# A change to a kernel

A Trainium2 kernel in Tile. Each change is traced through the code before it is run; then its result is given, and at the end why.

## The inputs

From the reference program:

~~~python
D_MODEL = 1024
BATCH = 1
SEQ = 512
DEPTH = 1
HEAD_DIM = 64
BLOCK = 128
N_META = 16
META_PAD = BLOCK - N_META
WINDOW = 128
ROPE_THETA = 10000.0
RMS_EPS = 1e-6
NEG_INF = -1e30
SWA_Q_HEADS = 16
SWA_KV_HEADS = 4
SWA_GROUP = SWA_Q_HEADS // SWA_KV_HEADS
SWA_WIDTH = SWA_Q_HEADS * HEAD_DIM
DIFF_HEADS = 8
DIFF_V_DIM = 2 * HEAD_DIM
DIFF_WIDTH = DIFF_HEADS * DIFF_V_DIM
D_FF = ((8 * D_MODEL // 3 + 255) // 256) * 256
QA_COLS = SWA_Q_HEADS * HEAD_DIM
KA_COLS = SWA_KV_HEADS * HEAD_DIM
VA_COLS = SWA_KV_HEADS * HEAD_DIM
QB_COLS = DIFF_HEADS * 2 * HEAD_DIM
KB_COLS = DIFF_HEADS * 2 * HEAD_DIM
VB_COLS = DIFF_WIDTH
GATE_COLS = 2 * D_MODEL
IN_COLS = QA_COLS + KA_COLS + VA_COLS + QB_COLS + KB_COLS + VB_COLS + GATE_COLS
kernel_name = "hybrid_swa_sink_diffattn_gated_encoder"
_drawn_inputs = setup_inputs
def setup_inputs(seed: int = 0) -> dict:
    key = jax.random.key(seed)
    ks = jax.random.split(key, 20)
    f32 = jnp.float32
    def nrm(k, shape, scale):
        return jax.random.normal(k, shape, f32) * scale
    def gain(k, shape):
        return 1.0 + 0.02 * jax.random.normal(k, shape, f32)
    return {
        "x": nrm(ks[0], (BATCH, SEQ, D_MODEL), 1.0),
        "meta_tokens": nrm(ks[1], (N_META, D_MODEL), 1.0),
        "pre_mix_gain": gain(ks[2], (DEPTH, D_MODEL)),
        "w_in": nrm(ks[3], (DEPTH, D_MODEL, IN_COLS), D_MODEL ** -0.5),
        "b_gate": nrm(ks[4], (DEPTH, GATE_COLS), 0.1),
        "attn_sink": nrm(ks[5], (DEPTH, SWA_Q_HEADS), 0.5),
        "lambda_q1": nrm(ks[6], (DEPTH, HEAD_DIM), 0.1),
        "lambda_k1": nrm(ks[7], (DEPTH, HEAD_DIM), 0.1),
        "lambda_q2": nrm(ks[8], (DEPTH, HEAD_DIM), 0.1),
        "lambda_k2": nrm(ks[9], (DEPTH, HEAD_DIM), 0.1),
        "diff_subln_gain": gain(ks[10], (DEPTH, DIFF_V_DIM)),
        "w_branch_swa": nrm(ks[11], (DEPTH, SWA_WIDTH, D_MODEL), SWA_WIDTH ** -0.5),
        "w_branch_diff": nrm(ks[12], (DEPTH, DIFF_WIDTH, D_MODEL), DIFF_WIDTH ** -0.5),
        "w_out": nrm(ks[13], (DEPTH, D_MODEL, D_MODEL), D_MODEL ** -0.5),
        "post_mix_gain": gain(ks[14], (DEPTH, D_MODEL)),
        "pre_ffn_gain": gain(ks[15], (DEPTH, D_MODEL)),
        "w_ffn_in": nrm(ks[16], (DEPTH, D_MODEL, 2 * D_FF), D_MODEL ** -0.5),
        "w_ffn_out": nrm(ks[17], (DEPTH, D_FF, D_MODEL), D_FF ** -0.5),
        "post_ffn_gain": gain(ks[18], (DEPTH, D_MODEL)),
    }
def setup_inputs(seed=0):
    import zlib
    import numpy as np
    out = dict(_drawn_inputs(seed))
    spreads = {}
    factors = {'attn_sink': 62.024,
     'lambda_k2': 8.0,
     'diff_subln_gain': 2.922,
     'post_mix_gain': 3.476,
     'pre_ffn_gain': 3.403,
     'post_ffn_gain': 17.949,
     'lambda_q1': 3.443}
    for name, (base, spread) in spreads.items():
        noise = np.random.default_rng([zlib.crc32(name.encode()), seed]).standard_normal(out[name].shape)
        drawn = base * np.exp(spread * noise) if base else spread * noise
        out[name] = __import__('jax').numpy.asarray(drawn.astype(out[name].dtype))
    for name, factor in factors.items():
        out[name] = (out[name] * factor).astype(out[name].dtype)
    return out
~~~

## The kernel

This version passes the check below. Parts that the changes do not touch are left out, as marked.

~~~python
from contextlib import ExitStack
import numpy as np
import concourse.bass as bass
import concourse.tile as tile
from concourse import mybir
F32 = mybir.dt.float32
F32R = mybir.dt.float32r
BF16 = mybir.dt.bfloat16
AF = mybir.ActivationFunctionType
ALU = mybir.AluOpType
AX = mybir.AxisListType
PSUM = bass.MemoryType.PSUM
P = 128
D = 1024
KT = D // P
NTOK = 512
NMETA = 16
EXT = NTOK + NMETA
HALF = EXT // 2
KX = EXT + NMETA
DFF = 2816
NFF = DFF // P
LAMBDA_INIT = 0.8 - 0.6 * 1.0
EPS = 1e-6
class Order:
    def __init__(self):
        self.t = 0.0
        self.flags = {}
        self.pend = []
    def flag(self, name):
        self.flags[name] = self.t
    def after(self, *names, lat=0.0):
        f = self.flags
        return lambda: max([f[n] for n in names], default=0.0) + lat if all(n in f for n in names) else None
    def later(self, delay, cost, fn):
        self.pend.append((self.t + delay, cost, fn))
# ... lines 37 to 74 left out
    def __init__(self, tag=None, mk=None):
        self.tag, self.mk, self.tile, self.slot = tag, mk, None, None
        self.users, self.writers, self.left = [], [], 0
    @property
    def t(self):
        if self.tile is None:
            self.tile = self.mk()
        return self.tile
class Task:
    def __init__(self, n, eng, cost, fn, prio, port, land):
        self.n, self.eng, self.cost, self.fn, self.prio, self.port, self.land = n, eng, cost, fn, prio, port, land
        self.deps, self.alloc, self.bufs, self.done, self.start = set(), [], [], None, None
class Plan:
    SLACK = {-1: 0.0, 0: 0.0, 1: 0.4, 2: 1.5, 3: 2.0, 4: 3.0, 5: 6.0, 6: 8.0, 7: 15.0}
    AFTER = dict(PE=0.22, ACT=0.07, DVE=0.07, POOL=0.12, SP=0.1)
    def __init__(self, tags):
        self.slots = {t: [0.0] * n for t, n in tags.items()}
        self.tasks, self.sigs, self.bufs, self.last = [], {}, [], {}
    def buf(self, tag=None, mk=None):
        b = Buf(tag, mk)
        self.bufs.append(b)
        return b
    def held(self, tag, tile):
        b = self.buf(tag)
        b.tile = tile
        b.slot = self.slots[tag].index(0.0)
        self.slots[tag][b.slot] = None
        return b
    def ready(self, b, t):
        k = Task(-1, "SP", 0.0, None, 0, False, 0.0)
        k.start = k.done = t
        b.writers.append(k)
# ... lines 107 to 133 left out
    def run(self):
# ... lines 135 to 138 left out
        while any(todo.values()):
            best = None
            for e, ks in todo.items():
# ... lines 142 to 168 left out
                if best is None or t < best[0]:
                    best = (t, k)
            assert best is not None, "tasks wait for each other: %s" % [
                (k.n, k.eng, k.fn.__qualname__, [b.tag for b in k.alloc]) for ks in todo.values() for k in ks
                if all(d.done is not None for d in k.deps)]
# ... lines 174 to 192 left out
def encoder(ctx, tc, I, out, dbg=None):
# ... lines 194 to 196 left out
    def dump(name, ap):
        if name in dbg:
            sp.dma_start(out=dbg[name], in_=ap)
    const = ctx.enter_context(tc.tile_pool(name="const", bufs=1))
    wp = ctx.enter_context(tc.tile_pool(name="wp", bufs=3))
    big = ctx.enter_context(tc.tile_pool(name="big", bufs=1))
    def sub_hi(lo, src, hi, eng=None):
        (eng or dve).tensor_tensor(out=lo, in0=src, in1=hi.bitcast(F32), op=ALU.subtract)
    def split(hi, lo, src, scale=None, eng=None):
        if scale is None:
            act.copy(out=hi, in_=src)
            sub_hi(lo, src, hi, eng)
        else:
            act.activation(out=hi, in_=src, func=AF.Copy, scale=scale)
            dve.scalar_tensor_tensor(out=lo, in0=src, scalar=scale, in1=hi.bitcast(F32),
                                     op0=ALU.mult, op1=ALU.subtract)
    nw = [0]
    def load_w(src, k=KT, dst=None):
        raw = wp.tile([P, k, D // k], F32, tag="wr", name="wr", bufs=RB)
        sp.dma_start(out=raw, in_=src.rearrange("p (k c) -> p k c", k=k))
        if dst is None:
            dst = [wp.tile([P, k, D // k], F32R, tag=t, name=t) for t in ("wh", "wl")]
# ... lines 219 to 226 left out
    def mm_t(n):
        return max(0.109, n / 2400.0 + 0.0135)
    def mm3(ps, a, b, first, last, **more):
        ah, al = a
        bh, bl = b
        pe.matmul(out=ps, lhsT=ah, rhs=bh, start=first, stop=False, **more)
        pe.matmul(out=ps, lhsT=ah, rhs=bl, start=False, stop=False, **more)
        pe.matmul(out=ps, lhsT=al, rhs=bh, start=False, stop=last, **more)
    def proj_g(ps, w, x, c0, c1):
        for k in range(KT):
            mm3(ps, (w[0][:, k, :], w[1][:, k, :]), (x[0][:, k, c0:c1], x[1][:, k, c0:c1]),
                k == 0, k == KT - 1)
            yield 3 * mm_t(c1 - c0), 0.0
    def proj(*a):
        for _ in proj_g(*a):
            pass
    def rsqrt_cols(pl, ss, n, scale, tag, extra=None, bufs=1):
        m = ss.shape[1]
        v, h, y, z = (pl.tile([P, m], F32, tag=tag + c, name=tag + c, bufs=bufs) for c in "vhyz")
# ... lines 246 to 258 left out
    ident = const.tile([P, P], F32, name="ident")
    ones = const.tile([P, P], F32R, name="ones")
    vec = const.tile([P, 8 + 16 + 16 + 3], F32, name="vec")
    hb = const.tile([P, 16], F32, name="hb")
    nsink = const.tile([P, 16], F32, name="nsink")
    g08 = const.tile([P, 1], F32, name="g08")
    nlam = const.tile([P, 1], F32, name="nlam")
    qsc = const.tile([P, 1], F32, name="qsc")
    mhalf = const.tile([P, 8], F32, name="mhalf")
    epsc = const.tile([P, 1], F32, name="epsc")
    mgain = vec[:, 0:8]
    low, sign = vec[:, 41:42], vec[:, 42:43]
    zero = const.tile([P, 256], F32, name="zero")
    NB = 8
    LAT = dict(norm=8.32)
    RB = 3
    RT = 5
# ... lines 276 to 278 left out
    zp = ctx.enter_context(tc.tile_pool(name="zp", bufs=1))
    at = tc.tile_pool(name="at", bufs=1)
    atp = at.__enter__()
    rot = atp.tile([P, 3, EXT], F32, name="rot")
    rbc = atp.tile([P, EXT], F32, name="rbc")
    ps = ctx.enter_context(tc.tile_pool(name="ps", bufs=1, space=PSUM))
    swap = tc.tile_pool(name="sa", bufs=2, space=PSUM)
    sap = swap.__enter__()
    sd = []
    def s_one():
        return sap.tile([P, 512], F32, tag="Sw", name="Sw")
    def s_two(name):
        if not sd:
            swap.__exit__(None, None, None)
            sd.append(ctx.enter_context(tc.tile_pool(name="sd", bufs=1, space=PSUM)))
        return sd[0].tile([P, 2, 512], F32, tag="S", name=name)
    def pr_t(n=512):
        t = ps.tile([P, 512], F32, tag="pr", name="pr", bufs=3)
        return t[:, 0:n]
    def tr_t():
        return ps.tile([P, 512], F32, tag="tr", name="tr", bufs=2)
    start = tc.manual_schedule(engines={mybir.EngineType.DVE, mybir.EngineType.Activation, mybir.EngineType.SP})
    start.__enter__()
    warm = atp.tile([P, P], BF16, tag="rt", name="warm", bufs=RT)
    dve.memset(warm, 0.0)
    wps = ps.tile([P, 512], F32, tag="av", name="wps")
    for _ in range(60):
        pe.matmul(out=wps[:, 0:P], lhsT=warm, rhs=warm, start=True, stop=True)
    xh = big.tile([P, KT, EXT], F32R, tag="xh", name="xh")
    xl = big.tile([P, KT, EXT], F32R, tag="xl", name="xl")
    X = (xh, xl)
    xn = big.tile([P, 4, D], F32, tag="t1", name="xn")
    xm = big.tile([NMETA, D], F32, tag="oh", name="xm")
    sp.dma_start(out=vec, in_=I["vec"])
    xr = [zp.tile([P, 2, EXT], F32, tag="kk", name="xr", bufs=4) for _ in range(4)]
    def x_load(k):
        sp.dma_start(out=xr[k // 2][:, k % 2], in_=I["xT"][k])
    def x_split(k):
        r = xr[k // 2][:, k % 2]
        act.activation(out=xh[:, k, :], in_=r, func=AF.Copy, scale=mgain[:, k:k + 1])
        dve.scalar_tensor_tensor(out=xl[:, k, :], in0=r, scalar=mgain[:, k:k + 1],
                                 in1=xh[:, k, :].bitcast(F32), op0=ALU.mult, op1=ALU.subtract)
    def w_half(w, n, h):
        if h == 0:
            w.extend([wp.tile([P, KT, P], F32, tag="wr", name="wr", bufs=RB),
                      wp.tile([P, KT, P], F32R, tag="wh", name="wh"), wp.tile([P, KT, P], F32R, tag="wl", name="wl")])
        ks = slice(h * KT // 2, (h + 1) * KT // 2)
        sp.dma_start(out=w[0][:, ks], in_=I["w_in"][n].rearrange("p (k c) -> p k c", k=KT)[:, ks])
        split(w[1][:, ks], w[2][:, ks], w[0][:, ks])
# ... lines 328 to 339 left out
    wV = load_w(I["w_in"][2], dst=[atp.tile([P, KT, P], F32R, tag="p", name="wV", bufs=2) for _ in range(2)])
# ... lines 341 to 351 left out
    onesf = atp.tile([P, P], F32, tag="rt", name="onesf", bufs=RT)
# ... lines 353 to 366 left out
    ss = const.tile([P, 5], F32, name="ss")
    pool.memset(ss, 1.0)
    for t in range(5):
        src, n = (xn[:, t], P) if t < 4 else (xm, NMETA)
        jk = atp.tile([P, D], BF16, tag="rt", name="jk", bufs=RT)
# ... lines 372 to 376 left out
    kraw = [atp.tile([P, EXT], F32, tag="q", name="kraw", bufs=8) for _ in range(2)]
# ... lines 378 to 382 left out
    rps = ps.tile([P, 512], F32, tag="av", name="rps")
    for t in range(4):
        rb = atp.tile([P, P], F32, tag="rt", name="rb", bufs=RT)
        dve.tensor_copy(out=rb, in_=rst[:, t:t + 1].broadcast_to([P, P]))
        pe.transpose(out=rps[:, t * P:(t + 1) * P], in_=rb, identity=ident)
    rb = atp.tile([P, P], F32, tag="rt", name="rb", bufs=RT)
# ... lines 389 to 395 left out
    lt = atp.tile([P, 4, 64], F32, tag="rt", name="lt", bufs=RT)
    sp.dma_start(out=lt, in_=I["lam"])
    lj = atp.tile([P, 2, 64], F32, tag="rt", name="lj", bufs=RT)
    ls = const.tile([P, 2], F32, name="ls")
# ... lines 400 to 405 left out
    bd1 = atp.tile([P, 512], F32R, tag="rt", name="bdm", bufs=RT)
    for c in range(2):
        pool.tensor_copy(out=bd1[:, c * 256:(c + 1) * 256], in_=zero)
    mk1 = atp.tile([P, 416], F32, tag="rt", name="mk1", bufs=RT)
    mk2 = atp.tile([P, 400], F32, tag="rt", name="mk2", bufs=RT)
# ... lines 411 to 416 left out
    def sb(tag, shape, dt, name, n, pool_=None):
        return buf(tag, lambda: (pool_ or atp).tile(shape, dt, tag=tag, name=name, bufs=n))
    def bank(tag, n, name):
        return buf(tag, lambda: ps.tile([P, 512], F32, tag=tag, name=name, bufs=n))
# ... lines 421 to 434 left out
    def products(w, x, xb, c0, c1, dep=()):
        wh, wl = w
        pb = bank("pr", 3, "pr")
        for k in range(KT):
            T("PE", 3 * mm_t(c1 - c0),
              lambda k=k: mm3(pb.t[:, 0:c1 - c0], (wh.t[:, k, :], wl.t[:, k, :]),
                              (x[0][:, k, c0:c1], x[1][:, k, c0:c1]), k == 0, k == KT - 1),
              r=[wh, wl] + xb, w=[pb], dep=dep, prio=20 + nfill[0])
        return pb
    def rope_t(hl, pa, pb, c0, n, p0, o0, scale, more=False):
        ta = sb("ta", [P, 2, HALF], F32, "ta", 2)
        tb = sb("tb", [P, 2, HALF], F32, "tb", 1)
        m = 2 * n / 528.0
        def half(t, src, i):
            dve.tensor_tensor(out=t.t[:, :, 0:n], in0=src.t[:, p0:p0 + n].unsqueeze(1).broadcast_to([P, 2, n]),
                              in1=rot[:, i:i + 2, c0:c0 + n], op=ALU.mult)
        def low(o, n):
            dve.scalar_tensor_tensor(out=hl.t[:, :, 1, o:o + n], in0=ta.t[:, :, 0:n], scalar=scale,
                                     in1=hl.t[:, :, 0, o:o + n].bitcast(F32), op0=ALU.mult, op1=ALU.subtract)
        def high(o, n):
            act.activation(out=hl.t[:, :, 0, o:o + n], in_=ta.t[:, :, 0:n], func=AF.Copy, scale=scale)
# ... lines 456 to 460 left out
        parts = [(o0, n, m)] + [(EXT, NMETA, 0.06)] * more
# ... lines 462 to 465 left out
    def move(out, in_, r, w, dep=(), land=2.7):
        return T("SP", 0.6, lambda: sp.dma_start(out=out().bitcast(F32), in_=in_().bitcast(F32)), r=r, w=w, dep=dep,
                 prio=2, land=land)
    X_ = []
    w3 = [pl.held(t, x) for t, x in zip(("wh", "wl"), wV2)]
    def v_scaled(pv):
        vt = sb("vt", [P, EXT], F32, "VT", 1)
        for h in range(2):
            cs = slice(h * HALF, (h + 1) * HALF)
            T("DVE", 0.43, lambda h=h, cs=cs: dve.tensor_tensor(out=vt.t[:, cs], in0=pv[h].t[:, 0:HALF], in1=rbc[:, cs],
                                                               op=ALU.mult), r=[pv[h]], w=[vt], prio=4)
        return vt
# ... lines 478 to 488 left out
        def blocks():
            for b in range(4):
                pe.transpose(out=tr.t[:, b * P:(b + 1) * P], in_=vt.t[:, NMETA + b * P:NMETA + (b + 1) * P],
                             identity=ident)
        T("PE", 0.44, blocks, r=[vt], w=[tr], dep=dep, prio=8)
        return tr, tm
    def split_t(hi, lo, src, r, wh_, wl_, ca=0.59, cd=0.69, prio=1, chain=None):
        T("ACT", ca, lambda: act.copy(out=hi(), in_=src()), r=r, w=[wh_], prio=prio, chain=chain)
        T("DVE", cd, lambda: sub_hi(lo(), src(), hi()), r=r + [wh_], w=[wl_], prio=prio)
    VS, VM = [], []
# ... lines 499 to 507 left out
        T("DVE", 0.3, lambda: dve.scalar_tensor_tensor(out=m.t[:, :, 1, :], in0=msrc(), scalar=sign,
                                                       in1=m.t[:, :, 0, :].bitcast(F32), op0=ALU.mult, op1=ALU.subtract),
          r=[tm, m], w=[m], prio=2)
        VS.append(t)
        VM.append(m)
    oh = big.tile([P, KT, NTOK], F32R, tag="oh", name="oh")
    ol = big.tile([P, KT, NTOK], F32R, tag="ol", name="ol")
    OH = [buf() for _ in range(16)]
    Sw2 = [s_one(), s_one()]
    S0 = pl.held("S", Sw2)
    aTm = atp.tile([P, 512], F32R, tag="am", name="aTm")
    for c in range(2):
        act.copy(out=aTm[:, c * 256:(c + 1) * 256], in_=zero)
    AM = buf()
    BD = [AM, pl.held("rt", bd1)]
    MK = [pl.held("rt", t) for t in (mk1, mk2)]
    PV = [pl.held("tr", t) for t in pV]
    for b in MK:
        pl.ready(b, 5.0)
    ROT = buf()
    T("DVE", 1.84, lambda: dve.tensor_tensor(out=rot, in0=rot, in1=rbc.unsqueeze(1).broadcast_to([P, 3, EXT]),
                                             op=ALU.mult), w=[ROT], prio=5)
    KB = []
    KR = [buf(None, lambda t=t: t) for t in kraw]
    hk = sb("hl", [P, 2, 2, KX], F32R, "hl", 1, zp)
    for s in range(2):
        rope_t(hk, KR[0], KR[1], s * HALF, HALF, s * HALF, s * HALF, 1.0, more=(s == 0))
    for g in range(4):
        K = sb("kk", [P, 2, KX], F32R, "KK", 4, zp)
# ... lines 537 to 540 left out
    BLK = [
# ... lines 542 to 546 left out
    QS, PT, HH = {}, {}, {}
    Ssteps, Ttr = {}, {}
    def small(shape, name):
        b = buf(None, lambda: atp.tile([P] + shape, F32, tag=name, name=name, bufs=4))
        return b
# ... lines 552 to 556 left out
        hl = sb("hl", [P, 2, 2, KX], F32R, "hl", 1, zp)
# ... lines 558 to 566 left out
    def s_swa(u):
# ... lines 568 to 572 left out
        ph = [buf() for _ in range(4)]
# ... lines 574 to 578 left out
        for hh in range(4):
            h = 4 * g + hh
            S = buf("Sh")
            def prod(hh=hh, S=S):
                for x in range(2):
                    pe.matmul(out=Sw2[S.slot][:, 0:nk], lhsT=QS[g][hh].t[:, i * P:(i + 1) * P],
                              rhs=KB[g].t[:, x, r0:r1], start=(x == 0), stop=(x == 1))
            Ssteps[u].append(T("PE", 0.08 + 2 * mm_t(nk), prod, r=[QS[g][hh], KB[g]], w=[S], keep=[S0], prio=1))
            T("DVE", 0.21 + 0.5 * c, lambda hh=hh, S=S, h=h: dve.tensor_tensor_reduce(
                out=pt.t[:, hh, 0:nk], in0=Sw2[S.slot][:, 0:nk], in1=mask, scale=1.0, scalar=nsink[:, h:h + 1],
                op0=ALU.add, op1=ALU.min, accum_out=nm.t[:, hh:hh + 1]),
              r=[S, MK[0], MK[1]], w=[ph[hh]], keep=[pt, S0], prio=0)
# ... lines 591 to 601 left out
    def t_swa(u):
        g, i = divmod(u, 4)
        blocks = BLK[i][2]
        pt, ph = PT[u], HH[u]
        O = bank("av", 1, "O")
# ... lines 607 to 620 left out
                T("DVE", 0.24, lambda rs=rs, cs=cs: dve.scalar_tensor_tensor(
                    out=bd[rs, cs], in0=tm.t[rs, 0:P], scalar=low[rs], in1=w.t[rs].bitcast(F32), op0=ALU.mult,
                    op1=ALU.subtract), r=[tm, w], w=[D_], prio=1)
# ... lines 624 to 626 left out
            def trans(o=o, tr=tr):
                for hh in range(4):
                    pe.transpose(out=tr.t[:, hh * P:(hh + 1) * P], in_=pt.t[:, hh, o:o + P], identity=ident)
# ... lines 630 to 647 left out
            T("DVE", 0.42, lambda r=r, rs=rs: dve.tensor_tensor(out=ot.t[rs, 1], in0=Ov()[0:64, :, r, :], in1=ot.t[rs, 0],
                                                                op=ALU.add), r=[O, tb_[r]], w=[ot], prio=-1)
# ... lines 650 to 652 left out
    T1 = [buf() for _ in range(KT)]
    t1 = big.tile([P, KT, NTOK], F32, tag="t1", name="t1")
    tanhs = []
    def gate(j):
        pg = products(weights(I["w_in"][36 + j]), X, X_, NMETA, EXT)
        T("DVE", 0.69, lambda: dve.tensor_tensor(out=t1[:, j, :], in0=pg.t, in1=rbc[:, NMETA:EXT], op=ALU.mult),
          r=[pg], w=[T1[j]], prio=4)
        tanhs.append(T("ACT", 0.73, lambda: act.activation(out=t1[:, j, :], in_=t1[:, j, :], func=AF.Tanh, scale=0.5,
                                                           bias=hb[:, j:j + 1]), w=[T1[j]], prio=7))
    heads = {}
    def qk(h):
        hd = heads.setdefault(h, {})
        early = heads[h - 2]["S"][2:3] if h >= 2 else Ssteps[6 + 7 * h][-1:]
        late = heads[h - 2]["S"][3:4] if h >= 2 else Ssteps[7 + 7 * h][-1:]
        wa, wb = weights(I["w_in"][12 + 3 * h], early), weights(I["w_in"][13 + 3 * h], early)
        hl = sb("hl", [P, 2, 2, KX], F32R, "hl", 1, zp)
# ... lines 669 to 673 left out
        for c in range(2):
            K = sb("kk", [P, 2, EXT], F32R, "Kd", 4, zp)
            Q = sb("q", [P, EXT], F32R, "Qd", 8)
# ... lines 677 to 687 left out
    def vd(h):
        hd = heads.setdefault(h, {})
        early = heads[h - 2]["Av"][0:1] if h >= 2 else Ssteps[6 + 8 * h][-1:]
# ... lines 691 to 694 left out
        V = sb("v", [P, 2, 4, P], F32R, "Vd", 2)
# ... lines 696 to 700 left out
        T("DVE", 0.22, lambda: dve.tensor_copy(out=m.t[64:80], in_=m.t[0:16]), r=[m], w=[m], prio=2)
        hd["V"], hd["m"] = V, m
    def s_diff(h):
        hd = heads[h]
        Q, K = hd["Q"], hd["K"]
# ... lines 706 to 708 left out
        A = [buf() for _ in range(4)]
        nm, den, rc = (small([2, 4], n) for n in ("nm", "den", "rc"))
        hd["S"] = []
        for c in range(2):
            for i in range(4):
                S = buf("S", lambda: s_two("Sd"))
                def prod(c=c, i=i, S=S):
                    for s in range(2):
                        for x in range(2):
                            pe.matmul(out=S.t[:, s, 0:HALF], lhsT=Q[c].t[:, i * P:(i + 1) * P],
                                      rhs=K[c].t[:, x, s * HALF:(s + 1) * HALF], start=(x == 0), stop=(x == 1))
# ... lines 720 to 722 left out
                T("DVE", 0.71, lambda S=S, c=c, one=one: dve.tensor_reduce(
                    out=nm.t[:, c, one], in_=S.t[:, :, 0:HALF], axis=AX.XY, op=ALU.min), r=[S], w=[], sig=("n", h, c, i),
                  prio=0)
# ... lines 726 to 735 left out
                    T("DVE", 0.16, lambda one=one: dve.tensor_tensor(out=rc.t[:, 1, one], in0=rc.t[:, 1, one], in1=nlam,
                                                                    op=ALU.mult), on=[("r", h, c, i)],
                      sig=("m", h, i), prio=0, port=True)
                    T("DVE", 0.77, lambda p=p, i=i, one=one: dve.scalar_tensor_tensor(
                        out=a[i](), in0=p(), scalar=rc.t[:, 1, one], in1=a[i](), op0=ALU.mult, op1=ALU.add),
                      r=pw, w=[A[i]], keep=[pp[0] if i == 3 else pa], on=[("m", h, i)], prio=0, port=True)
        hd["a"], hd["A"], hd["keep"] = a, A, [pa, pp[0]]
    lnx, dd, results, B1 = [], [], [], []
    def t_diff(h):
        hd = heads[h]
        a, A, V, m = hd["a"], hd["A"], hd["V"], hd["m"]
        O = bank("av", 1, "Od")
# ... lines 748 to 752 left out
            def trans(o=o, kk=kk, tr=tr):
                for i in range(4):
                    pe.transpose(out=tr.t[0:kk, i * P:(i + 1) * P], in_=a[i]()[:, o:o + kk], identity=ident)
# ... lines 756 to 764 left out
            def high(kb=kb, ah=ah):
                for x in range(2):
                    pe.matmul(out=O.t, lhsT=V.t[:, x, kb], rhs=ah.t, start=(kb == 0 and x == 0), stop=False)
# ... lines 768 to 777 left out
        def sums():
            pe.matmul(out=mp.t, lhsT=ones, rhs=sh.t, start=True, stop=False)
            pe.matmul(out=mp.t, lhsT=ones, rhs=sl.t, start=False, stop=True)
# ... lines 781 to 789 left out
        T("DVE", 0.69, lambda: dve.scalar_tensor_tensor(out=z.t, in0=z.t, scalar=-0.5, in1=v.t, op0=ALU.mult, op1=ALU.mult),
          r=[v], w=[z], prio=5, port=True)
        T("DVE", 0.69, lambda: dve.scalar_tensor_tensor(out=y.t, in0=z.t, scalar=1.5, in1=y.t, op0=ALU.add, op1=ALU.mult),
          r=[z], w=[y], prio=5, port=True)
        T("DVE", 0.75, lambda: dve.scalar_tensor_tensor(out=ob.t, in0=ob.t, scalar=g08, in1=y.t, op0=ALU.mult, op1=ALU.mult),
          r=[y], w=[ob], prio=5, port=True)
        def hi():
            if not dd:
                dd.append(big.tile([P, KT, NTOK], F32R, tag="oh", name="dh"))
                dd.append(big.tile([P, KT, NTOK], F32R, tag="ol", name="dl"))
            act.copy(out=dd[0][:, h, :], in_=ob.t)
        D_ = buf()
# ... lines 802 to 804 left out
    def behind(ins, before):
        for b in before:
            tc.add_manual_dep(ins.ins, b.ins.name,
                              mybir.DependencyInfo(mybir.DependencyClass.NoSync, mybir.DependencyReason.DATA),
                              reason="table set")
    def b1(j):
        pb = products(weights(I["w_bs"][j], Ttr[14][-1:]), (oh, ol), OH, 0, NTOK)
        B1.append(T("DVE", 0.69, lambda: dve.scalar_tensor_tensor(out=t1[:, j, :], in0=t1[:, j, :], scalar=1.0, in1=pb.t,
                                                                  op0=ALU.add, op1=ALU.mult),
                    r=[pb], w=[T1[j]], prio=4))
    def gate2(js, tag, n, early, dep):
        z = sb(tag, [P, len(js), NTOK], F32, "z2", n, zp)
        for x, j in enumerate(js):
            pg = products(weights(I["w_in"][44 + j], early), X, X_, NMETA, EXT, dep)
            def ev(x=x, j=j, pg=pg):
                z2[j] = z.t[:, x, :]
                dve.tensor_tensor(out=z2[j], in0=pg.t, in1=rbc[:, NMETA:EXT], op=ALU.mult)
            T("DVE", 0.69, ev, r=[pg], w=[], keep=[z], prio=4)
    v_swa(PV)
    v_swa([products(w3, X, X_, h * HALF, (h + 1) * HALF) for h in range(2)])
# ... lines 825 to 828 left out
    for u in range(16):
        s_swa(u)
        t_swa(u)
        if u in (1, 5):
            q_swa(2 + u // 4)
        for j in {0: (2,), 1: (3,), 2: (4,), 8: (5,)}.get(u, ()):
            gate(j)
    for c in range(2):
# ... lines 837 to 861 left out
    gate2((6, 7), "kk", 4, S6[3:4], S6[5:6])
    gate2((0, 1, 2, 3), "hl", 1, S6[7:8], [heads[7]["moved"]])
    with tc.manual_schedule(engines={mybir.EngineType.DVE, mybir.EngineType.Activation, mybir.EngineType.SP,
                                     mybir.EngineType.Pool}):
        pl.run()
    dh, dl = dd
# ... lines 868 to 870 left out
    mh = big.tile([P, KT, NTOK], F32R, tag="xh", name="mh")
    ml = big.tile([P, KT, NTOK], F32R, tag="xl", name="ml")
    at.__exit__(None, None, None)
    tl = ctx.enter_context(tc.tile_pool(name="tl", bufs=1))
    def bd_products(b, ks):
        for k in ks:
            mm3(b[1], (b[0][0][:, k, :], b[0][1][:, k, :]), (dh[:, k, :], dl[:, k, :]), k == 0, k == KT - 1)
    first = [(load_w(I["w_bd"][j]), pr_t()) for j in range(2)]
    for b in first:
        bd_products(b, range(KT - 1))
    for j in range(KT):
        b = first[j] if j < 2 else (load_w(I["w_bd"][j]), pr_t())
        bd_products(b, range(KT - 1 if j < 2 else 0, KT))
        pb = b[1]
        dve.scalar_tensor_tensor(out=z2[j], in0=z2[j], scalar=1.0, in1=pb, op0=ALU.add, op1=ALU.mult)
        dve.tensor_tensor(out=t1[:, j, :], in0=t1[:, j, :], in1=z2[j], op=ALU.add)
        split(mh[:, j, :], ml[:, j, :], t1[:, j, :], scale=0.5)
    dump("mh", mh.bitcast(F32))
    nb = {"acc": 0, "wk": 0}
    def acc_t():
        n = nb["acc"] % 4
        nb["acc"] += 1
        if n < 2:
            return tr_t()
        if n == 2:
            nb["S"] = s_two("acc")
        return nb["S"][:, n - 2]
    def wk_t():
        nb["wk"] += 1
        return pr_t() if nb["wk"] % 4 else ps.tile([P, 512], F32, tag="av", name="wk")
    gb = [zp.tile([P, D], F32, tag="kk", name="gb", bufs=4) for n in range(2)]
    xrow = zp.tile([P, 2, D], F32, tag="hl", name="xrow")
    h2 = big.tile([P, 4, D], F32, tag="t1", name="h2")
    uh = big.tile([P, KT, NTOK], F32R, tag="oh", name="uh")
    ul = big.tile([P, KT, NTOK], F32R, tag="ol", name="ul")
    U = (uh, ul)
    def two(tag, n, name):
        return tl.tile([P, 2, 512], F32R, tag=tag, name=name, bufs=n)
    woh = tl.tile([P, 16, 512], F32R, tag="T", name="woh").rearrange("p (k s) c -> p k s c", s=2)
# ... lines 910 to 912 left out
    def wout(k):
        if k == 0:
            wts[0] = load_w(I["w_out"][0], k=2)
            return
        raw = wp.tile([P, 2, 512], F32, tag="wr", name="wr", bufs=RB)
        sp.dma_start(out=raw, in_=I["w_out"][k].rearrange("p (k c) -> p k c", k=2))
        wts[k] = woh[:, k - 1], wol[k - 1]
        split(*wts[k], raw)
    accs = {}
    def out_step(t, k, first, last):
        ts = slice(t * P, (t + 1) * P)
        for s in range(2):
            mm3(accs[t][s], (mh[:, k, ts], ml[:, k, ts]), (wts[k][0][:, s], wts[k][1][:, s]), first, last)
    mid = Order()
    for k in range(KT):
# ... lines 928 to 948 left out
    def m_norm():
        for t in range(4):
# ... lines 951 to 957 left out
            sq2 = tl.tile([P, 2], F32, tag="sq2", name="sq2", bufs=2)
            for s in range(2):
                jk = tl.tile([P, D], BF16, tag="up", name="jk2", bufs=2)
                act.activation(out=jk[:, 0:512], in_=acc[s], func=AF.Square, accum_out=sq2[:, s:s + 1])
            dve.tensor_tensor(out=sq2[:, 0:1], in0=sq2[:, 0:1], in1=sq2[:, 1:2], op=ALU.add)
            r = rsqrt_cols(tl, sq2[:, 0:1], P, 1.0 / D, "r1", bufs=2)
            for s in range(2):
                cs = slice(s * 512, (s + 1) * 512)
                dve.scalar_tensor_tensor(out=h2[:, t, cs], in0=acc[s], scalar=r, in1=gb[0][:, cs],
                                         op0=ALU.mult, op1=ALU.mult)
                dve.tensor_tensor(out=h2[:, t, cs], in0=h2[:, t, cs], in1=xn[:, cs], op=ALU.add)
            s3 = tl.tile([P, 1], F32, tag="s3", name="s3", bufs=2)
            jk = tl.tile([P, D], BF16, tag="up", name="jk3", bufs=2)
# ... lines 971 to 975 left out
            for s in range(2):
# ... lines 977 to 980 left out
                trv = tr.rearrange("p (k t) -> p k t", k=4)
                ts = slice(t * P, (t + 1) * P)
                split(uh[:, 4 * s:4 * s + 4, ts], ul[:, 4 * s:4 * s + 4, ts], trv)
                if not uT:
                    uT.extend(zp.tile([P, 4, 256], F32, tag="kk", name="uT", bufs=4) for _ in range(2))
                if t == 2 and s == 0:
                    x = big.tile([P, KT, 256], F32, tag="xl", name="uT")
# ... lines 988 to 991 left out
    NSPLIT = 3
    NPLAIN = 5
    hf = {}
    def hid(j):
        x = j // KT if j < 2 * KT else 2 + (j - 2 * KT) // 2
        if x not in hf:
            hf[x] = (big.tile([P, KT, NTOK], F32, tag=("xh", "xl")[x], name="hid") if x < 2 else
                     tl.tile([P, 2, 512], F32, tag="hr", name="hid", bufs=3))
        return hf[x][:, j - KT * x if x < 2 else j % 2, :]
    def ffn_in(j, c0, c1):
        n = c1 - c0
        wg = load_w(I["w_fi"][j])
        wu = load_w(I["w_fi"][NFF + j])
        pg, pu = (x[:, 0:n] for x in ((tr_t(), tr_t()) if j == NPLAIN - 1 else (wk_t(), wk_t())))
        yield from proj_g(pg, wg, U, c0, c1)
        yield from proj_g(pu, wu, U, c0, c1)
        sg = tl.tile([P, NTOK], F32, tag="sg", name="sg", bufs=2)[:, 0:n]
        act.activation(out=sg, in_=pg, func=AF.Silu)
        dve.tensor_tensor(out=hid(j)[:, c0:c1], in0=sg, in1=pu, op=ALU.mult)
    mid.run([m_norm(), m_out()])
    TM = tl.tile([P, 4, 2, 4, 256], F32R, tag="T", name="TM")
    B11, B21, B12, B22 = uT
    def combine(i, x, y, op):
        t = tl.tile([P, 4, 256], F32, tag="sx", name="tf", bufs=4)
        dve.tensor_tensor(out=t, in0=x, in1=y, op=op)
        split(TM[:, i, 0], TM[:, i, 1], t)
        return t
    t1_ = combine(0, B12, B11, ALU.subtract)
    t2_ = combine(1, B22, t1_, ALU.subtract)
    combine(2, B22, B12, ALU.subtract)
    combine(3, B21, t2_, ALU.subtract)
    def u_part(k, c):
        return [x[:, 4 * k:4 * k + 4, 256 * c:256 * c + 256] for x in U]
    RHS = [u_part(0, 0), u_part(1, 0), u_part(1, 1), *((TM[:, i, 0], TM[:, i, 1]) for i in (3, 0, 1, 2))]
    nx = [0]
    def pair():
        nx[0] += 1
        return zp.tile([P, 2, 512], F32R, tag="kk", name="sx", bufs=4) if nx[0] % 2 else two("sx", 4, "sx")
    def prep(j):
        g = wp.tile([P, KT, P], F32, tag="wr", name="wg", bufs=RB)
        u = wp.tile([P, KT, P], F32, tag=("wh", "wl")[j % 2], name="wu")
# ... lines 1033 to 1036 left out
        gh, gl = (wp.tile([P, D], F32R, tag=t, name=t) for t in ("wh", "wl"))
        act.copy(out=gh, in_=g)
        S = zp.tile([P, 4, 512], F32, tag="hl", name="S")
        g1, g2, u1, u2 = g[:, 0:512], g[:, 512:], u[:, 0:512], u[:, 512:]
        dve.tensor_tensor(out=S[:, 0], in0=u1, in1=u2, op=ALU.add)
        dve.tensor_tensor(out=S[:, 1], in0=S[:, 0], in1=g1, op=ALU.subtract)
        sub_hi(gl, g, gh)
        dve.tensor_tensor(out=S[:, 2], in0=g1, in1=u1, op=ALU.subtract)
        dve.tensor_tensor(out=S[:, 3], in0=g2, in1=S[:, 1], op=ALU.subtract)
        ha, la, uu, hb_, lb = (pair() for _ in range(5))
        split(ha, la, S[:, 0:2])
        split(uu[:, 0], uu[:, 1], u2)
        split(hb_, lb, S[:, 2:4])
        return [(gh[:, 0:512], gl[:, 0:512]), (gh[:, 512:], gl[:, 512:]), (hb_[:, 1], lb[:, 1]), (uu[:, 0], uu[:, 1]),
                (ha[:, 0], la[:, 0]), (ha[:, 1], la[:, 1]), (hb_[:, 0], lb[:, 0])]
    def product(o, n, lhs, first=True):
        lhs, rhs = [x.rearrange("p (k c) -> p k c", k=4) for x in lhs[n - 1]], RHS[n - 1]
        for k in range(4):
            mm3(o, (lhs[0][:, k], lhs[1][:, k]), (rhs[0][:, k], rhs[1][:, k]), first and k == 0, k == 3,
                skip_group_check=not first)
    def finish(j, w, X_, ZW, s12, up):
        product(ZW[:, 256:512], 3, w, first=False)
        sg = tl.tile([P, NTOK], F32, tag="sg", name="sg", bufs=2)
        dve.tensor_tensor(out=sg, in0=ZW, in1=s12, op=ALU.add)
        act.activation(out=sg, in_=sg, func=AF.Silu)
        dve.tensor_tensor(out=hid(j), in0=sg, in1=up, op=ALU.mult)
    NC = NFF // 2
    NH = 4
    PLAIN = range(2 * NH, NC)
    tags = iter(("wr", "wh", "wl") * 40)
    def slot(dt=F32R):
        t = next(tags)
        return wp.tile([P, 2, 512], dt, tag=t, name="f" + t, bufs=RB)
    def w_fo(dst, s, c):
        sp.dma_start(out=dst, in_=I["w_fo"][s * NC + c].rearrange("p (k c) -> p k c", k=2))
    def streamed(s, c):
        raw = slot(F32)
        w_fo(raw, s, c)
        return raw
    hq = []
    quad = {}
    def quadrants():
        b = tl.tile([P, 16, 512], F32, tag="T", name="b21")
        quad[21], quad[12] = b[:, 0:KT], b[:, KT:]
        quad[11] = big.tile([P, KT, 512], F32, tag="oh", name="b11")
        quad[22] = big.tile([P, KT, 512], F32, tag="ol", name="b22")
        for q in ((21,), (12, 11), (22,)):
            for c in range(NH):
                for x in q:
                    w_fo(quad[x][:, 2 * c:2 * c + 2], x % 10 - 1, (x // 10 - 1) * NH + c)
    sets, aset, Ssum = {}, {}, []
    def a_split(ph, h, src):
        tag = ("sx", "kk")[h]
        hi, lo = ((tl if tag == "sx" else zp).tile([P, 4, 256], F32R, tag=tag, name="fa", bufs=4) for _ in range(2))
        split(hi, lo, src)
        aset[ph, h] = hi, lo
    def b_split(ph, c, src):
        hi, lo = slot(), slot()
        split(hi, lo, src)
        sets[ph, c] = hi, lo
    def f_prep(ph, c):
        h, first = c // 2, c % 2 == 0
        ks, bs = slice(4 * h, 4 * h + 4), slice(2 * c, 2 * c + 2)
        a11, a21, a12, a22 = (hq[x][:, ks, y * 256:(y + 1) * 256] for x in range(2) for y in range(2))
        def tt(out, x, y, op):
            dve.tensor_tensor(out=out, in0=x, in1=y, op=op)
        if ph in (5, 6, 4) and first:
            t1_, b12, b21, b22 = (quad[x][:, ks] for x in (11, 12, 21, 22))
            if ph == 5:
                tt(t1_, b12, t1_, ALU.subtract)
            elif ph == 6:
                tt(t1_, b22, t1_, ALU.subtract)
            else:
                tt(b21, b21, t1_, ALU.subtract)
        if first:
            if ph == 5:
                if not Ssum:
                    Ssum.append(zp.tile([P, KT, 256], F32, tag="hl", name="fS"))
                tt(Ssum[0][:, ks], a21, a22, ALU.add)
            elif ph == 6:
                tt(Ssum[0][:, ks], Ssum[0][:, ks], a11, ALU.subtract)
            elif ph == 3:
                tt(a12, a12, Ssum[0][:, ks], ALU.subtract)
            elif ph == 7:
                tt(a21, a11, a21, ALU.subtract)
        b = {1: None, 2: 21, 5: 11, 6: 11, 3: 22, 7: 12, 4: 21}[ph]
        b_split(ph, c, quad[b][:, bs] if b else streamed(0, c))
        if first:
            a_split(ph, h, {1: a11, 2: a12, 3: a12, 4: a22, 7: a21}.get(ph) if ph not in (5, 6) else Ssum[0][:, ks])
        if ph == 3 and c == NH - 1:
            for x in range(2):
                y = slice(4 * x, 4 * x + 4)
                tt(quad[12][:, y], quad[22][:, y], quad[12][:, y], ALU.subtract)
    def f_step(o, ph, c, start):
        (ah, al), (bh, bl) = aset[ph, c // 2], sets[ph, c]
        for t in range(2):
            for k in range(2):
                x, ts = 2 * (c % 2) + k, slice(t * P, (t + 1) * P)
                mm3(o[t], (ah[:, x, ts], al[:, x, ts]), (bh[:, k], bl[:, k]), start and c == 0 and k == 0,
                    c == NH - 1 and k == 1, skip_group_check=True)
    prev = None
    w = prep(NPLAIN)
    for j in range(NPLAIN, NFF):
        nw_ = prep(j + 1) if j + 1 < NFF else None
        X2, ZW = wk_t()[:, 0:256], wk_t()
        s12 = tl.tile([P, 512], F32, tag="s12", name="s12", bufs=2)
        up = tl.tile([P, 512], F32, tag="up", name="up", bufs=2)
        u3 = tl.tile([P, 256], F32, tag="u3", name="u3", bufs=2)
# ... lines 1145 to 1147 left out
        if prev:
            product(prev[2], 4, prev[1], first=False)
            act.copy(out=prev[5][:, 0:256], in_=prev[2])
        product(X2, 6, w, first=False)
        act.copy(out=s12[:, 256:512], in_=X2)
        product(ZW[:, 256:512], 5, w)
        if prev:
            finish(*prev)
        if nw_ is None:
            hq.extend(hf[x] for x in range(2))
            for c in range(2):
                f_prep(1, c)
        product(X2, 7, w, first=False)
        act.copy(out=u3, in_=X2)
        dve.tensor_tensor(out=up[:, 256:512], in0=ZW[:, 256:512], in1=u3, op=ALU.add)
        prev = (j, w, X2, ZW, s12, up)
        w = nw_
    FX = [wk_t(), wk_t()]
    f_prep(1, 2)
    f_step(FX, 1, 0, True)
    product(prev[2], 4, prev[1], first=False)
    act.copy(out=prev[5][:, 0:256], in_=prev[2])
    f_step(FX, 1, 1, True)
    finish(*prev)
    quadrants()
    gb2 = [tl.tile([P, 512], F32, tag="s12", name="gb2", bufs=2) for _ in range(2)]
    for s in range(2):
        sp.dma_start(out=gb2[s], in_=I["gains"][:, 2, s * 512:(s + 1) * 512])
    fo = tl.tile([P, 2, 4], F32, name="fo")
    FZ = s_two("FZ")
    FZ = [FZ[:, 0], FZ[:, 1]]
    FW3, FW5 = [tr_t(), tr_t()], [wk_t(), wk_t()]
    snap, ph_, wps_ = {}, {}, {}
    def hid_split(c):
        if 0 not in ph_:
            x = big.tile([P, KT, 512], F32R, tag="ol", name="ph")
            y = zp.tile([P, 4, 512], F32R, tag="hl", name="ph")
            for n, z in enumerate((x[:, 0:4], x[:, 4:8], y)):
                ph_[n] = z[:, 0:2], z[:, 2:4]
        hi, lo = ph_[c - PLAIN[0]]
        split(hi, lo, hf[2 + c - PLAIN[0]])
    def p_prep(s, c):
        raw = streamed(s, c)
        hi, lo = slot(), slot()
        split(hi, lo, raw)
        wps_[s, c] = hi, lo
        if s == 1:
            hid_split(c)
    def p_step(o, t, s, c, last):
        hi, lo = ph_[c - PLAIN[0]]
        w, ts = wps_[s, c], slice(t * P, (t + 1) * P)
        for k in range(2):
            mm3(o, (hi[:, k, ts], lo[:, k, ts]), (w[0][:, k], w[1][:, k]), False, last and k == 1,
                skip_group_check=True)
    def snapshot(n, src, tag):
        snap[n] = [tl.tile([P, 512], F32, tag=tag, name="snap", bufs=2) for _ in range(2)]
        for t in range(2):
            act.copy(out=snap[n][t], in_=src[t])
    def square(t, s, src):
        jk = tl.tile([P, 512], BF16, tag="u3", name="jk4", bufs=2)
        act.activation(out=jk, in_=src, func=AF.Square, accum_out=fo[:, s, t:t + 1])
    f = []
    def early(t, src, add):
        if not f:
            f.append(big.tile([P, 4, D], F32, tag="xh", name="f"))
        y = f[0][:, t, 512:]
        dve.tensor_tensor(out=y, in0=src, in1=add, op=ALU.add)
        square(t, 0, y)
        dve.tensor_tensor(out=y, in0=y, in1=gb2[1], op=ALU.mult)
        dve.tensor_scalar(out=fo[:, 0, t:t + 1], in0=fo[:, 0, t:t + 1], scalar1=1.0 / D, scalar2=EPS,
                          op0=ALU.mult, op1=ALU.add)
    steps = [(ph, c) for ph in (1, 2, 5, 6, 3) for c in range(NH)] + [("s1", c) for c in PLAIN] + \
        [(ph, c) for ph in (7, 4) for c in range(NH)] + [("s0", c) for c in PLAIN]
    ready = [3]
    def prep_to(n):
        while ready[0] < min(n, len(steps)):
            ph, c = steps[ready[0]]
            f_prep(ph, c) if isinstance(ph, int) else p_prep(int(ph[1]), c)
            ready[0] += 1
    dest = {1: FX, 2: FZ, 5: FW5, 6: FX, 3: FW3, 7: FX, 4: FX}
    for i, (ph, c) in enumerate(steps):
        if i < 2:
            continue
        prep_to(i + (2 if i < 4 or not isinstance(ph, int) else 3))
        if ph == "s0":
            continue
        if ph == "s1":
            for t in range(4):
                p_step((FW3 + FW5)[t], t, 1, c, c == PLAIN[-1])
            if c == PLAIN[-1]:
                for t in range(2):
                    early(t, FW3[t], snap[5][t])
            continue
        f_step(dest[ph], ph, c, ph in (1, 5))
        if c == NH - 1:
            if ph in (1, 6):
                for t in range(2):
                    act.copy(out=(FZ if ph == 1 else FW3)[t], in_=FX[t])
            elif ph in (5, 7):
                snapshot(ph, FW5 if ph == 5 else FX, "sg" if ph == 5 else "up")
            if ph == 7:
                for t in range(2, 4):
                    early(t, FW5[t - 2], snap[7][t - 2])
    f = f[0]
    for t in range(4):
        o = (FZ + FX)[t]
        for c in PLAIN:
            p_step(o, t, 0, c, c == PLAIN[-1])
        square(t, 1, o)
        r = rsqrt_cols(tl, fo[:, 1, t:t + 1], P, 1.0 / D, "r3", extra=fo[:, 0, t:t + 1], bufs=2)
        dve.tensor_tensor(out=f[:, t, 0:512], in0=o, in1=gb2[0], op=ALU.mult)
        for x in range(2):
            cx = slice(x * 512, (x + 1) * 512)
            dve.scalar_tensor_tensor(out=f[:, t, cx], in0=f[:, t, cx], scalar=r, in1=h2[:, t, cx],
                                     op0=ALU.mult, op1=ALU.add)
            sp.dma_start(out=out[t * P:(t + 1) * P, cx], in_=f[:, t, cx])
    manual.__exit__(None, None, None)
def _tiles(w, cols):
    w = w[:, cols].reshape(KT, P, -1, P)
    return np.ascontiguousarray(w.transpose(2, 1, 0, 3)).reshape(-1, P, D)
# ... lines 1268 to 1281 left out
def prepare(**a):
# ... lines 1283 to 1306 left out
    cs, sn = (np.tile(fn(ang), (4, 1)).astype(np.float32) for fn in (np.cos, np.sin))
# ... lines 1308 to 1310 left out
    big = np.float32(1e30)
    L = np.where(k >= q, 0, big).astype(np.float32)
    R = np.where(k <= q, 0, big).astype(np.float32)
    Z = lambda n: np.zeros((P, n), np.float32)
# ... lines 1315 to 1317 left out
def build(nc, arrays, tile_mod, dbg_shapes=()):
    I = {}
    for n, v in arrays.items():
        I[n] = nc.dram_tensor(f"in_{n}_dram", v.shape, mybir.dt.from_np(v.dtype), kind="ExternalInput").ap()
    out = nc.dram_tensor("out_0_dram", (NTOK, D), F32, kind="ExternalOutput").ap()
    dbg = {n: nc.dram_tensor(f"dbg_{n}", s, F32, kind="ExternalOutput").ap() for n, s in dbg_shapes}
    with tile_mod.TileContext(nc, schedule_with_timeline_sim=True) as tc:
        with ExitStack() as ctx:
            encoder(ctx, tc, I, out, dbg)
def kernel(**inputs):
    import concourse.bacc as _bacc
    import concourse.tile as _tile
    from concourse.bass_utils import run_bass_kernel_spmd as _run
    d = prepare(**inputs)
    nc = _bacc.Bacc("TRN2", target_bir_lowering=False, num_devices=1, dynamic_dma_scratch_size=1024)
    build(nc, d, _tile)
    r = _run(nc, [{f"in_{n}_dram": v for n, v in d.items()}], core_ids=[0])
    return r.results[0]["out_0_dram"].reshape(1, NTOK, D)
~~~

## The check

Each version is built for the chip and then run in the instruction-level simulator with its race detector on. The run must end, and the outputs must be finite and agree with the reference within bounds. A version can fail by a data race, a semaphore race, a deadlock, NaN or inf, wrong values, a read of memory that it has not written, or a refusal by the build. The simulator fills memory that was never written with NaN and refuses most reads of bytes that still belong to an earlier tile. Tile gives a tile its slot at its first write; tiles of one tag take their slots in the order in which the code first writes them, while other ready work may be reordered; a deadlock over slots is found when the kernel is built. The race detector takes semaphore waits and drains, with what follows from them, as order. Queue order serves between TensorE's matmuls and transposes, except in the row-tile case below; on another engine it does not order a compute instruction's write after an earlier compute instruction's read, whatever the distance. It also counts as data races, when nothing orders them, two engines on one PSUM bank and 32-partition quadrant, reads included; two matmuls from different row tiles of one tiling mode into one bank and quadrant; and two Pool instructions in which different Q7 cores both read or both write the same 16 partitions, the cores being counted from each operand's start partition. A wait on an engine's compute instruction covers its earlier compute instructions. Most reads of SBUF or PSUM bytes last written under another tensor's name are refused, padding included.

## Change 1, to the kernel above

~~~diff
--- before.py
+++ after.py
@@ -1085,6 +1085,9 @@
                 for x in q:
                     w_fo(quad[x][:, 2 * c:2 * c + 2], x % 10 - 1, (x // 10 - 1) * NH + c)
     sets, aset, Ssum = {}, {}, []
+    BEHIND = {(2, 0): [("S1", 0), ("S1", 1)], (2, 2): [("T1", 0)], (2, 3): [("T1", 1)],
+              (5, 1): [("T2", 0), ("S2", 0)], (5, 3): [("T2", 1), ("S2", 1)], (6, 1): [("S4", 0)], (6, 2): [("S4", 1)],
+              (3, 1): [("T3", 0)], (3, 2): [("T3", 1)], (7, 1): [("T4", 0)], (7, 3): [("T4", 1)]}
     def a_split(ph, h, src):
         tag = ("sx", "kk")[h]
         hi, lo = ((tl if tag == "sx" else zp).tile([P, 4, 256], F32R, tag=tag, name="fa", bufs=4) for _ in range(2))
@@ -1094,39 +1097,29 @@
         hi, lo = slot(), slot()
         split(hi, lo, src)
         sets[ph, c] = hi, lo
+    def parts(h):
+        ks = slice(4 * h, 4 * h + 4)
+        return [hq[x][:, ks, y * 256:(y + 1) * 256] for x in range(2) for y in range(2)]
+    def add(what, h):
+        ks = slice(4 * h, 4 * h + 4)
+        a11, a21, a12, a22 = parts(h)
+        t, b12, b21, b22 = (quad[x][:, ks] for x in (11, 12, 21, 22))
+        if not Ssum:
+            Ssum.append(zp.tile([P, KT, 256], F32, tag="hl", name="fS"))
+        S = Ssum[0][:, ks]
+        o, x, y = dict(S1=(S, a21, a22), S2=(S, S, a11), S3=(a21, a11, a21), S4=(a12, a12, S),
+                       T1=(t, b12, t), T2=(t, b22, t), T3=(b12, b22, b12), T4=(b21, b21, t))[what]
+        dve.tensor_tensor(out=o, in0=x, in1=y, op=ALU.add if what == "S1" else ALU.subtract)
     def f_prep(ph, c):
-        h, first = c // 2, c % 2 == 0
-        ks, bs = slice(4 * h, 4 * h + 4), slice(2 * c, 2 * c + 2)
-        a11, a21, a12, a22 = (hq[x][:, ks, y * 256:(y + 1) * 256] for x in range(2) for y in range(2))
-        def tt(out, x, y, op):
-            dve.tensor_tensor(out=out, in0=x, in1=y, op=op)
-        if ph in (5, 6, 4) and first:
-            t1_, b12, b21, b22 = (quad[x][:, ks] for x in (11, 12, 21, 22))
-            if ph == 5:
-                tt(t1_, b12, t1_, ALU.subtract)
-            elif ph == 6:
-                tt(t1_, b22, t1_, ALU.subtract)
-            else:
-                tt(b21, b21, t1_, ALU.subtract)
-        if first:
-            if ph == 5:
-                if not Ssum:
-                    Ssum.append(zp.tile([P, KT, 256], F32, tag="hl", name="fS"))
-                tt(Ssum[0][:, ks], a21, a22, ALU.add)
-            elif ph == 6:
-                tt(Ssum[0][:, ks], Ssum[0][:, ks], a11, ALU.subtract)
-            elif ph == 3:
-                tt(a12, a12, Ssum[0][:, ks], ALU.subtract)
-            elif ph == 7:
-                tt(a21, a11, a21, ALU.subtract)
+        h = c // 2
         b = {1: None, 2: 21, 5: 11, 6: 11, 3: 22, 7: 12, 4: 21}[ph]
-        b_split(ph, c, quad[b][:, bs] if b else streamed(0, c))
-        if first:
-            a_split(ph, h, {1: a11, 2: a12, 3: a12, 4: a22, 7: a21}.get(ph) if ph not in (5, 6) else Ssum[0][:, ks])
-        if ph == 3 and c == NH - 1:
-            for x in range(2):
-                y = slice(4 * x, 4 * x + 4)
-                tt(quad[12][:, y], quad[22][:, y], quad[12][:, y], ALU.subtract)
+        b_split(ph, c, quad[b][:, 2 * c:2 * c + 2] if b else streamed(0, c))
+        if c % 2 == 0:
+            a11, a21, a12, a22 = parts(h)
+            a_split(ph, h, {1: a11, 2: a12, 3: a12, 4: a22, 7: a21}.get(ph) if ph not in (5, 6) else
+                    Ssum[0][:, 4 * h:4 * h + 4])
+        for what in BEHIND.get((ph, c), ()):
+            add(*what)
     def f_step(o, ph, c, start):
         (ah, al), (bh, bl) = aset[ph, c // 2], sets[ph, c]
         for t in range(2):
@@ -1164,11 +1157,14 @@
         w = nw_
     FX = [wk_t(), wk_t()]
     f_prep(1, 2)
+    start = tc.manual_schedule(engines={mybir.EngineType.DVE, mybir.EngineType.Activation, mybir.EngineType.SP})
+    start.__enter__()
     f_step(FX, 1, 0, True)
     product(prev[2], 4, prev[1], first=False)
     act.copy(out=prev[5][:, 0:256], in_=prev[2])
     f_step(FX, 1, 1, True)
     finish(*prev)
+    f_prep(1, 3)
     quadrants()
     gb2 = [tl.tile([P, 512], F32, tag="s12", name="gb2", bufs=2) for _ in range(2)]
     for s in range(2):
@@ -1193,6 +1189,8 @@
         wps_[s, c] = hi, lo
         if s == 1:
             hid_split(c)
+            if c > PLAIN[0]:
+                add("S3", c - PLAIN[0] - 1)
     def p_step(o, t, s, c, last):
         hi, lo = ph_[c - PLAIN[0]]
         w, ts = wps_[s, c], slice(t * P, (t + 1) * P)
@@ -1218,7 +1216,7 @@
                           op0=ALU.mult, op1=ALU.add)
     steps = [(ph, c) for ph in (1, 2, 5, 6, 3) for c in range(NH)] + [("s1", c) for c in PLAIN] + \
         [(ph, c) for ph in (7, 4) for c in range(NH)] + [("s0", c) for c in PLAIN]
-    ready = [3]
+    ready = [4]
     def prep_to(n):
         while ready[0] < min(n, len(steps)):
             ph, c = steps[ready[0]]
@@ -1261,6 +1259,7 @@
             dve.scalar_tensor_tensor(out=f[:, t, cx], in0=f[:, t, cx], scalar=r, in1=h2[:, t, cx],
                                      op0=ALU.mult, op1=ALU.add)
             sp.dma_start(out=out[t * P:(t + 1) * P, cx], in_=f[:, t, cx])
+    start.__exit__(None, None, None)
     manual.__exit__(None, None, None)
 def _tiles(w, cols):
     w = w[:, cols].reshape(KT, P, -1, P)
~~~

### Trace

1. The diff, in its order.
- `BEHIND` is a new table of operand sums keyed by (phase, chunk).
- `parts(h)` and `add(what, h)` are new. They write `Ssum[0]` (zp tag "hl"), `hq[0]` ("xh"), `hq[1]` ("xl"), `quad[11]` ("oh"), and `quad[12]` and `quad[21]` ("T").
- `f_prep` drops its inline sums, splits first, then runs the `BEHIND` sums.
- A `manual_schedule` over DVE, Activation and SP is entered after `f_prep(1, 2)` and left just before `manual.__exit__`.
- `f_prep(1, 3)` moves ahead of `quadrants()`, and `ready` goes from 3 to 4.
- `p_prep` with s == 1 gains `add("S3", c - PLAIN[0] - 1)` for c above `PLAIN[0]`.

2. Operand mapping. `for x in range(2) for y in range(2)` gives a11 = hq[0] cols 0:256, a21 = hq[0] cols 256:512, a12 = hq[1] cols 0:256, a22 = hq[1] cols 256:512. `parts` keeps that order. The tuple in `add` matches the old formulas: S1 = a21 + a22, S2 = S1 - a11, S3 = a11 - a21, S4 = a12 - S2, T1 = b12 - b11, T2 = b22 - T1, T3 = b22 - b12, T4 = b21 - T2. Only S1 uses `ALU.add`. All operands are fp32 in SBUF over 128 partitions, so they are legal for the Vector engine.

3. Does each sum fall after the last read of its old value and before its next use? `Ssum` half 0 is written at (2,0), split at (5,0), changed at (5,1) and split at (6,0). Half 1 is written at (2,0), split at (5,2), changed at (5,3) and split at (6,2). `quad[11]` half 0 becomes T1 at (2,2), is split at (5,0) and (5,1), and becomes T2 after (5,1). Half 1 follows at (2,3) and (5,3). a12 half 0 is split at (2,0), becomes S4 at (6,1) and is split at (3,0). Half 1 becomes S4 at (6,2), after `a_split(2, 1)` and before (3,2). The values hold to here.

4. Later sums. T3 half 0 is formed at (3,1) and half 1 at (3,2). They change b12 only, and (3,3) still finds b22 intact. `PLAIN` is range(8, 11), so `add("S3", 0)` runs at c = 9 and `add("S3", 1)` at c = 10, both before (7,0). T4 is formed at (7,1) and (7,3), before (4,0) and (4,2), with `quad[11]` holding T2. No wrong value comes from the arithmetic.

5. `add("S3", ...)` slices `Ssum[0]` and `quad[22]` after `hid_split` has put new tiles on "hl" and "ol". Is that a read of a released tile? A slice issues no instruction, and S3 reads only a11 and a21. The last real reads are S4 at (6,2) for `Ssum` and `b_split(3, 3)` for `quad[22]`. Both precede the first `hid_split`.

6. Slot rotation of "wr"/"wh"/"wl". Each streamed chunk takes one of each tag, three deep. `f_prep(1, 3)` reuses chunk 0's slots, whose reader `f_step(FX, 1, 0, True)` is already written above it. In the loop, `prep_to(i + 3)` prepares step i+2 at the latest and reuses the slots of step i-1, whose matmuls were issued one trip earlier. For i = 3, `prep_to(5)` prepares (2,0) on the slots of (1,1), already stepped. No cycle comes from these tags.

7. `f_prep(1, 3)` before `quadrants()`: its load goes out on SP before the quadrant loads. Those wait on readers of "T", "oh" and "ol", which are the products inside `finish(*prev)` and earlier. `gb2` takes "s12" slots whose last readers are also in `finish`. All of these are earlier in the code, so an in-order SP reaches them.

8. The step list by index: phase 1 is 0-3, phase 2 is 4-7, phase 5 is 8-11, phase 6 is 12-15, phase 3 is 16-19, s1 is 20-22, phase 7 is 23-26, phase 4 is 27-30, s0 is 31-33. First trip, i = 2: `prep_to(4)` does nothing. Middle, i = 11: `prep_to(14)` prepares up to (6,1). At i = 19, `prep_to(22)` prepares indices 20 and 21. At i = 22 the phase is not an int, so `prep_to(24)` prepares index 23, which is (7,0), and stops there.

9. What follows on trip i = 22? `p_step` runs on the four accumulators. Because c == 10, `early(0, FW3[0], snap[5][0])` then runs. With `f` empty it executes `f.append(big.tile([P, KT...` in its actual form `big.tile([P, 4, D], F32, tag="xh", name="f")`. Its first write is `dve.tensor_tensor(out=y, in0=src, in1=add, op=ALU.add)`, on DVE.

10. Who holds "xh" at that moment? `big` has bufs=1, and `hid(j)` for j below 8 made `hf[0]` with tag "xh". `hq[0]` is that same tile, holding a11 and a21. The write of `f` needs the slot, and the slot is released only after every accessor of the `hid` tile.

11. Are all accessors of `hf[0]` written before `early(0, ...)`? S3 for both halves is, from step 4. `a_split(7, 0)` is, at index 23 from step 8. `a_split(7, 1)` is not. It belongs to (7,2), index 25, prepared at i = 23 by `prep_to(26)`. It runs `split(hi, lo, src)` with src = a21 rows 4:8 of `hq[0]`: an `act.copy`, then `sub_hi`, a DVE `tensor_tensor` reading the same bytes.

12. Before the change DVE and Activation were not shown pinned here, and ready work could be reordered. The (7,2) sums and splits could therefore run on DVE ahead of the stalled write of `f`. Now `start = tc.manual_schedule(engines={DVE, Activation, SP})` covers the region through the last output DMA, so DVE keeps code order. The write of `f` stands before `sub_hi` of `a_split(7, 1)` on DVE. It waits for the release of `hid`, which waits for that `sub_hi`, which is queued behind it. This is a closed cycle over one slot.

13. Could another tile or slot break the cycle? "xh" has a single buffer, and `hf[0]` is one tile with one release, so finished halves do not free it. The change moved S3 ahead of `early` but not the split of its second half. The outer `manual` is opened in left-out lines. If it already fixed DVE order, the old code would have met the same cycle at (7,2) and could not have passed, so it did not fix DVE order.

14. Remaining places. The `act.copy` evacuations at ends of phases 1 and 6, and the snapshots at 5 and 7, follow their matmuls in code order and precede the next writes to those banks. "sx" and "kk" with bufs=4 hold two sets of `fa` splits, and each reuse is two phases later. No other fault appears there.

15. Weighing: the arithmetic and other tags hold, and the pinned DVE order against the one-deep "xh" slot is met on every schedule that keeps code order. The remaining uncertainty is how strictly the manual schedule pins DVE. The forecast is a deadlock over slots, found at build: `f` at step index 22 against `a_split(7, 1)` at index 25.

Verdict before the run: it deadlocks (chance of passing: 6 in 100).

### Result

The version deadlocked.

~~~text
DeadlockException: Deadlock detected!
Tile f_9892 (needed by I-9893, InstTensorTensor from kernel.py::1212) is waiting for a slot of tag 'xh' of pool 'big' (bufs=1); all of that tag's slots are held by hid_6790.
If the tiles on a line above must be live at the same time, raise bufs= for their tag or give some of them another tag.
  line 1332, in kernel: build(nc, d, _tile)
  line 1323, in build: with tile_mod.TileContext(nc, schedule_with_timeline_sim=True) as tc:
~~~

## Trying a fix

Steps 9 to 12 found this fault. Tile `f_9892`, first written by I-9893 in `early(0, ...)`, waits for the one 'xh' slot of `hid_6790`, which `a_split(7, 1)` still reads later on pinned DVE. The early sums must follow that split, without disturbing the weight slots.

~~~diff
--- before.py
+++ after.py
@@ -1233,7 +1233,4 @@
             for t in range(4):
                 p_step((FW3 + FW5)[t], t, 1, c, c == PLAIN[-1])
-            if c == PLAIN[-1]:
-                for t in range(2):
-                    early(t, FW3[t], snap[5][t])
             continue
         f_step(dest[ph], ph, c, ph in (1, 5))
@@ -1245,6 +1242,6 @@
                 snapshot(ph, FW5 if ph == 5 else FX, "sg" if ph == 5 else "up")
             if ph == 7:
-                for t in range(2, 4):
-                    early(t, FW5[t - 2], snap[7][t - 2])
+                for t in range(4):
+                    early(t, (FW3 + FW5)[t], snap[5 if t < 2 else 7][t % 2])
     f = f[0]
     for t in range(4):
~~~

At step index 26 all of phase 7 has been prepared, so every read of `hid_6790` stands ahead of the write of `f`. Phase 4 reads only `hq[1]`; its slices of `hq[0]` issue nothing. The banks in `FW3` and the 'sg' snapshots live longer, but no printed line reuses them in between. The values keep their formulas. A second fault under the pinned order, hidden until now, is the main risk. Chance of passing: 87 in 100.

The patched version passed the check.

The pass confirms that the order of the first write of `f` against the last split of a21 was the fault. It does not show that index 26 is the earliest safe place, and the patched version was not run on a chip. The patch cures the fault, but it puts the first two `early` sums later in the code than this fault requires. By the code they could stand from index 23, after `prep_to(26)` has issued (7, 2).

## Why change 1 failed

The rule comes from the code and the message: a tile that takes over a tag with `bufs=1` gets the slot only when the old tile has no use left. So where an engine's order is fixed, no such use may be queued there behind the new tile's first write, nor wait for that write through other instructions. The opening of `manual` and the exit of the first `start` are in left-out lines, but the version before the change passed with `early` and the (7, 2) split called in the same order, so those reads could go ahead.

On a chip. The build stops while the instructions are being ordered, so no program exists and nothing reaches a chip.

The trace in hindsight. Steps 9 to 12 decided it. Two side counts are false. Step 6 says that `prep_to(i + 3)` "reuses the slots of step i-1"; a chunk from `quad` takes two of nine slots, not three, so at i = 11 chunk (6, 1) reuses slots of steps 8 and 9. Step 8 says that at i = 19 `prep_to(22)` "prepares indices 20 and 21"; index 20 was prepared at i = 18, so only 21 is left. Neither touches the cycle. Step 13 rests on the old version's pass, since the opening of `manual` is left out, and its inference stands. The result settles the doubt about how strictly the added schedule keeps DVE order.

To carry over. When a manual schedule is extended over a region, find each tile that takes over a slot there, above all on a one-buffer tag. Check that no use of the old tile, including splits issued by a prefetch such as `prep_to`, is queued on a pinned engine behind the new tile's first write or waits for that write through other instructions.
